# Encoder layer: SwiGLU blocks around gated attention and Fourier mixing, 256 tokens

A Trainium2 kernel in Tile, and a series of changes to it. Each change is traced through the code, then its result is given.

The layer runs a SwiGLU block, a mixing stage with attention and a Fourier branch, and a second SwiGLU block over 256 tokens of width 2048. `split` divides fp32 operands into F32R parts `hi` and `lo`, and `mm3` multiplies them with three matmuls. In `ffn`, weight pieces are loaded into `wraw` or `b8`, split into slots of `wring` or `b8`, and queued in a `Line`, which calls each step's `ready` ahead of its `use`. There VectorE, ScalarE and TensorE keep code order under `manual_schedule`, while semaphores and slot releases follow from the recorded accesses. `last_rows` then finishes the block, normalises, and forms the first column products of the next stage from `w_next`, with VectorE in fixed order.

## The inputs

The reference program's inputs, by name, type and shape:

~~~text
x: float32 [1, 256, 2048]
ffn1_pre_g: float32 [1, 2048]
ffn1_w_gate: float32 [1, 2048, 5632]
ffn1_w_up: float32 [1, 2048, 5632]
ffn1_w_down: float32 [1, 5632, 2048]
ffn1_post_g: float32 [1, 2048]
mix_pre_g: float32 [1, 2048]
w_in: float32 [1, 2048, 8192]
b_gate: float32 [1, 2, 2048]
q_norm_g: float32 [1, 128]
k_norm_g: float32 [1, 128]
w_attn_o: float32 [1, 2048, 2048]
w_fourier: float32 [1, 1024, 2048]
w_out: float32 [1, 2048, 2048]
mix_post_g: float32 [1, 2048]
ffn2_pre_g: float32 [1, 2048]
ffn2_w_gate: float32 [1, 2048, 5632]
ffn2_w_up: float32 [1, 2048, 5632]
ffn2_w_down: float32 [1, 5632, 2048]
ffn2_post_g: float32 [1, 2048]
~~~

## The kernel

This version passes the check below. Parts that the changes do not touch are left out, as marked.

~~~python
import math
from contextlib import ExitStack
import numpy as np
import concourse.bass as bass
import concourse.tile as tile
from concourse import mybir
from concourse._compat import with_exitstack
F32 = mybir.dt.float32
F32R = mybir.dt.float32r
BF16 = mybir.dt.bfloat16
I32 = mybir.dt.int32
AF = mybir.ActivationFunctionType
ALU = mybir.AluOpType
AX = mybir.AxisListType
P = 128
D = 2048
S = 256
NT = S // P
KD = D // P
F = 5632
NB = 512
CK = 4
CW = CK * NB
HD = 128
NH = 16
NKV = 4
GROUPS = 8
GH = GROUPS // 2
HW = 64
OW = GH * (HW - 1)
PO = 2 * (HW - 1)
NS = 2 * GH
EW = OW + NS
NYR = 72
EPS = 1e-6
QSCALE = HD ** -0.5
WP = 2
RAW_BUFS = 5
RING = 6
RING_B8 = 2
RAW_B8 = (0, 2, 4, 6)
SPARE = (None, None, "chunk", "u")
SPARE_NEXT = ("b8", None, None, None)
B8 = 12
PLAIN = 2
BY_SEVEN = (0, 1, 2, 4, 5, 6)
CH = 3
WARM = 8
F_AHEAD = 4
BY_POOL = ()
@with_exitstack
def encoder_layer(
    ctx: ExitStack,
    tc: tile.TileContext,
    x, xgT,
    f1_gate, f1_up, f1_gu, f1_down, f1_post,
    mix_pre, w_in, w_f, b_gate, q_g, k_g, w_ao, w_fo, w_fn, w_out, mix_post,
    f2_pre, f2_gate, f2_up, f2_gu, f2_down, f2_post,
    rope_cos, rope_sin, dft_pos, dft_ch, dft_ones, dft_mid, ident_in,
    out,
):
    nc = tc.nc
    pool = lambda name, bufs, **k: ctx.enter_context(tc.tile_pool(name=name, bufs=bufs, **k))
    const = pool("const", 1)
    wraw = pool("wraw", RAW_BUFS)
    wring = pool("wring", RING)
    b8 = pool("b8", B8)
    chunk = pool("chunk", CH)
    wk = pool("wk", 8)
    xpool = pool("xpool", 3)
    sm = pool("sm", 8)
    pmm = pool("pmm", 5, space=bass.MemoryType.PSUM)
    ptr = pool("ptr", 3, space=bass.MemoryType.PSUM)
    V, A, T = nc.vector, nc.scalar, nc.tensor
    def load(dst, src):
        nc.sync.dma_start(dst, src)
    def big(name, dt=F32, shape=None):
        return b8.tile(shape or [P, D], dt, tag="b8", name=name)
    def work(name, shape=None):
        return wk.tile(shape or [P, NB], F32, tag="wk", name=name)
    def workr(name, shape=None):
        return wk.tile(shape or [P, NB], F32R, tag="wk", name=name)
    def small(name, n):
        if n < 4:
            return sm.tile([P, n], F32, tag="sm" + str(n), name=name)
        return sm.tile([P, 5], F32, tag="sm5", name=name)[:, 0:n]
    latest = {}
    def split(hi, lo, src):
        a = A.activation(hi, src, AF.Copy)
        v = V.tensor_tensor(out=lo, in0=src, in1=hi.bitcast(F32), op=ALU.subtract)
        latest["A"], latest["V"] = a.ins, v.ins
    def mm3(ps, lh, ll, rh, rl, first, last, onto=False):
        T.matmul(ps, lh, rh, start=first, stop=False, skip_group_check=onto)
        T.matmul(ps, lh, rl, start=False, stop=False, skip_group_check=onto)
        return T.matmul(ps, ll, rh, start=False, stop=last, skip_group_check=onto)
    ident = const.tile([P, P], F32, name="ident")
    def piece(src, k0, n, pools=None):
        shape, part = [P, WP, NB], slice(0, n)
        raw = wraw.tile(shape, F32, tag="raw", name="raw")[:, part, :]
        load(raw, src.rearrange("p (k c) -> p k c", k=CK)[:, k0:k0 + n, :])
        pl, th, tl = pools or (wring, "hi", "lo")
        hi = pl.tile(shape, F32R, tag=th, name="whi")[:, part, :]
        lo = pl.tile(shape, F32R, tag=tl, name="wlo")[:, part, :]
        split(hi, lo, raw)
        return [(hi[:, k, :], lo[:, k, :]) for k in range(n)]
    def pieces(src, spare=None):
        whole = {}
        def part(k0):
            if spare in (None, "chunk"):
                return piece(src, k0, WP, (chunk, "ch_hi", "ch_lo") if spare else None)
            if not whole:
                for c in ("h", "l"):
                    shape = [P, CK, NB]
                    whole[c] = big("w" + c, F32R, shape)
            raw = wraw.tile([P, WP, NB], F32, tag="raw", name="raw")
            load(raw[:], src.rearrange("p (k c) -> p k c", k=CK)[:, k0:k0 + WP, :])
            hi, lo = (whole[c][:, k0:k0 + WP, :] for c in "hl")
            split(hi, lo, raw[:])
            return [(hi[:, j, :], lo[:, j, :]) for j in range(WP)]
        return [lambda k0=k0: part(k0) for k0 in range(0, CK, WP)]
    def weights(src, spare=None):
        return [t for load_part in pieces(src, spare) for t in load_part()]
    def rsqrt_steps(ssq, n, inv, name, mult=1.0, pre=None):
        up = (8.0 / 3.0 / mult) ** 2
        a, y, t, w, q, z, t2, w2, r = (small(name + c, n) for c in "aytwqzuvr")
        i = sm.tile([P, n], I32, tag="smi" + str(n), name=name + "i")
# ... lines 127 to 141 left out
    def rsqrt(*args, **kw):
        for r, _ in rsqrt_steps(*args, **kw):
            pass
        return r
    def transpose4(src, hi_dst, lo_dst):
        pt = ptr.tile([P, 4, P], F32, tag="tr", name="pt")
        for j in range(4):
            T.transpose(pt[:, j, :], src[:, j * P:(j + 1) * P], ident[:])
        split(hi_dst, lo_dst, pt[:])
    def new_chunk(name):
        return (chunk.tile([P, 4, S], F32R, tag="ch_hi", name=name + "h"),
                chunk.tile([P, 4, S], F32R, tag="ch_lo", name=name + "l"))
    def new_u(t):
        return tuple(big(f"u{c}{t}", F32R, [P, KD, P]) for c in "hl")
    def col_block(u, w, nb, between=(), at=()):
        at = list(at)
        ps = [pmm.tile([P, NB], F32, tag="mm", name="pc") for _ in range(NT)]
# ... lines 159 to 175 left out
    def row_part(ch, wt, t, cb, y, first=False, part=slice(0, NB), onto=False):
        ps = pmm.tile([P, NB], F32, tag="mm", name="pr")[:, part]
# ... lines 178 to 189 left out
        return mm
    def row_block(ch, w, rb, y, first, between=(), inside={}):
        for cb in range(D // NB):
            wt = weights(w[rb, cb])
            if cb < len(between) and between[cb]:
                with tc.issue_after(mm.ins):
                    between[cb]()
            for t in range(NT):
                if (cb, t) in inside:
                    with tc.issue_after(mm.ins):
                        inside[cb, t]()
                mm = row_part(ch, wt, t, cb, y, first)
    def row_blocks(chs, w, rb, y, between=()):
        for cb in range(D // NB):
# ... lines 204 to 206 left out
            ps = [pmm.tile([P, NB], F32, tag="mm", name="pr") for _ in range(NT)]
# ... lines 208 to 216 left out
    def last_rows(ch, w, rb, y, norm, nxt=None, w_next=None):
        ws = [weights(w[rb, cb], spare=SPARE[cb]) for cb in range(D // NB)]
        def row(t, cb):
            mm, ps = row_part(ch, ws[cb], t, cb, y, onto=True)
            norm.block(t, cb, ps)
            return mm
# ... lines 223 to 238 left out
        def give(t, *bs):
            for b in bs:
                norm.add(t, b)
            for b in bs:
                nxt.times(t, b)
        def turn_behind(mm, t, *bs):
            with tc.issue_after(mm.ins):
                for b in bs:
                    nxt.turn(t, b)
        ps = [pmm.tile([P, NB], F32, tag="mm", name="pc") for _ in range(NT)]
        def col(t, kg):
            for k in range(kg * CK, kg * CK + CK):
                hi, lo = wn[k // WP][k % WP]
                mm = mm3(ps[t][:], nxt.u[t][0][:, k, :], nxt.u[t][1][:, k, :], hi, lo, k == 0, k == KD - 1)
            return mm
        def more(kg, i):
            wn.append(parts[kg][i]())
        with tc.manual_schedule(engines={mybir.EngineType.DVE}):
# ... lines 257 to 272 left out
            def in_chain():
                yield
                more(2, 1)
                yield
                yield
                turn_behind(mm, 0, 3)
            norm.scale(1, beside=in_chain())
            col(0, 1)
            more(3, 0)
            give(1, 0)
            more(3, 1)
            mm = col(0, 2)
            turn_behind(mm, 1, 0)
# ... lines 286 to 294 left out
    def bcast(src, name):
        g = big(name)
        load(g[:], src.partition_broadcast(P))
        return g
    def cbs(a, cb):
        return a[:, cb * NB:(cb + 1) * NB]
    class PostNorm:
        def __init__(self, y, h, g_post, half, store=None):
            self.y, self.h, self.g, self.half, self.store = y, h, g_post, half, store
            ends = [0, 512, 1024, 1536, 1792, D] if store else range(0, D + 1, NB)
            self.parts = [(a, b - a) for a, b in zip(ends, ends[1:])]
            self.ssq = [small(f"ssq{t}", len(self.parts)) for t in range(NT)]
            self.pre, self.c = {}, {}
        def part(self, a, i):
            lo, n = self.parts[i]
            return a[:, lo:lo + n]
        def block(self, t, i, ps):
            y = self.part(self.y[t], i)
            junk = work("junk", [P, self.parts[i][1]])
            sq = A.activation(junk[:], ps, AF.Square, accum_out=self.ssq[t][:, i:i + 1])
            if self.store:
                A.activation(y, ps, AF.Copy)
                nc.gpsimd.tensor_tensor(out=y, in0=y, in1=self.part(self.g, i), op=ALU.mult)
                return
            m = V.tensor_tensor(out=y, in0=ps, in1=self.part(self.g, i), op=ALU.mult)
            tc.add_manual_dep(m.ins, sq.ins.name, mybir.DependencyInfo(mybir.DependencyClass.Sync, mybir.DependencyReason.DATA),
                              reason="one reader of a PSUM bank at a time")
        def sums(self, t):
            up = (8.0 / 3.0 / self.half) ** 2
            tot = small("tot", 1)
            V.tensor_reduce(out=tot[:], in_=self.ssq[t][:, 0:len(self.parts) - 1], axis=AX.X, op=ALU.add)
            self.pre[t] = small("pre", 1)
            V.tensor_scalar(out=self.pre[t][:], in0=tot[:], scalar1=up / D, scalar2=EPS * up, op0=ALU.mult, op1=ALU.add)
        def scale(self, t, beside=()):
            beside = iter(beside)
            last = self.ssq[t][:, len(self.parts) - 1:len(self.parts)]
            for self.c[t], _ in rsqrt_steps(last, 1, 1.0 / D, "c", self.half, pre=self.pre[t][:]):
                next(beside, None)
            for _ in beside:
                pass
        def add(self, t, i):
            h = self.part(self.h[t], i)
            V.scalar_tensor_tensor(out=h, in0=self.part(self.y[t], i), scalar=self.c[t][:, 0:1], in1=h,
                                   op0=ALU.mult, op1=ALU.add)
            if self.store:
                self.store(t, *self.parts[i])
    class NextInput:
        def __init__(self, y, h, g_pre):
            self.y, self.h, self.g = y, h, g_pre
            self.u, self.rs, self.ssq = {}, {}, {}
        def times(self, t, b):
            eng = nc.gpsimd if (t, b) in BY_POOL else V
            eng.tensor_tensor(out=cbs(self.y[t], b), in0=cbs(self.h[t], b), in1=cbs(self.g, b), op=ALU.mult)
        def turn(self, t, b):
            if t not in self.u:
                self.u[t] = new_u(t)
            bs = slice(4 * b, 4 * b + 4)
            transpose4(cbs(self.y[t], b), self.u[t][0][:, bs, :], self.u[t][1][:, bs, :])
        def finish(self):
            self.squares(1)
            for _ in zip(self.root(0), self.root(1)):
                pass
        def squares(self, t):
            self.ssq[t] = small("ssn", 4)
            for b in range(4):
                junk = work("junk")
                A.activation(junk[:], cbs(self.h[t], b), AF.Square, accum_out=self.ssq[t][:, b:b + 1])
        def root(self, t):
            tot = small("tot", 1)
            yield V.tensor_reduce(out=tot[:], in_=self.ssq[t][:], axis=AX.X, op=ALU.add)
            for self.rs[t], _ in rsqrt_steps(tot[:], 1, 1.0 / D, f"r{t}"):
                yield
    class Forms:
        def __init__(self, u, rs):
            self.u, self.rs, self.seven, self.plain = u, rs, {}, {}
            self.rooms, self.used, self.size, self.full = [], 0, 0, 0
        def put(self, src):
            out, n = [], src.shape[1]
            while len(out) < n:
                if self.used == self.size:
                    self.full += 1
                    if self.full <= 3:
                        self.rooms, self.used, self.size = [big("f" + c, F32R, [P, KD, P]) for c in "hl"], 0, KD
                    else:
                        rest = xpool.tile([P, 4, P], F32R, tag="xt", name="frest")
                        self.rooms, self.used, self.size = [rest[:, 0:2, :], rest[:, 2:4, :]], 0, 2
                a = len(out)
                m = min(n - a, self.size - self.used)
                hi, lo = (r[:, self.used:self.used + m, :] for r in self.rooms)
                split(hi, lo, src[:, a:a + m, :])
                out += [(hi[:, i, :], lo[:, i, :]) for i in range(m)]
                self.used += m
            return out
        def rows(self):
            pt = ptr.tile([P, NT, P], F32, tag="tr", name="pt")
            for t in range(NT):
                b = work("b", [P, P])
                V.tensor_scalar(out=b[:], in0=ident[:], scalar1=0.0, scalar2=self.rs[t][:, 0:1], op0=ALU.mult, op1=ALU.add)
                T.transpose(pt[:, t, :], b[:], ident[:])
            self.r = work("r", [P, S])
            A.activation(self.r[:], pt[:].rearrange("p t c -> p (t c)"), AF.Copy)
        def chunk(self, kg):
            ks = slice(kg * CK, (kg + 1) * CK)
            a = chunk.tile([P, CK, S], F32, tag="ch_hi", name="un")
            for t in range(NT):
                V.tensor_tensor(out=a[:, :, t * P:(t + 1) * P], in0=self.u[t][0][:, ks, :].bitcast(F32),
                                in1=self.u[t][1][:, ks, :].bitcast(F32), op=ALU.add)
            V.tensor_tensor(out=a[:], in0=a[:], in1=self.r[:].unsqueeze(1).to_broadcast([P, CK, S]), op=ALU.mult)
            for q in range(CK // 2):
                pair = kg * CK // 2 + q
                if pair in BY_SEVEN:
                    f = chunk.tile([P, 7, P], F32, tag="ch_lo", name="sf")
                    k0, k1 = 2 * q, 2 * q + 1
                    a11, a12, a21, a22 = a[:, k0, 0:P], a[:, k1, 0:P], a[:, k0, P:S], a[:, k1, P:S]
                    A.activation(f[:, 0:2, :], a[:, k0:k1 + 1, 0:P], AF.Copy)
                    A.activation(f[:, 2, :], a22, AF.Copy, scale=-1.0)
                    V.tensor_tensor(out=f[:, 3, :], in0=a21, in1=a22, op=ALU.add)
                    V.tensor_tensor(out=f[:, 4, :], in0=f[:, 3, :], in1=a11, op=ALU.subtract)
                    V.tensor_tensor(out=f[:, 5, :], in0=a11, in1=a21, op=ALU.subtract)
                    V.tensor_tensor(out=f[:, 6, :], in0=a12, in1=f[:, 4, :], op=ALU.subtract)
                    self.seven[pair] = self.put(f[:])
                else:
                    four = self.put(a[:, 2 * q:2 * q + 2, :].rearrange("p k (t c) -> p (k t) c", t=NT))
                    for i in range(2):
                        self.plain[2 * pair + i] = four[NT * i:NT * i + NT]
    turn = {"n": 0, "more": False}
    def ring(src):
        n = src.shape[1]
        i = turn["n"] = (turn["n"] + 1) % (RING + RING_B8)
        if turn["more"] and i % 4 == 1:
            both = big("w2", F32R, [P, 2, WP, NB])
            hi, lo = both[:, 0], both[:, 1]
        else:
            hi = wring.tile([P, WP, NB], F32R, tag="hi", name="whi")
            lo = wring.tile([P, WP, NB], F32R, tag="lo", name="wlo")
        split(hi[:, 0:n, :], lo[:, 0:n, :], src)
        return [(hi[:, i, :], lo[:, i, :]) for i in range(n)]
    def raw_piece(src, i):
        raw = wraw.tile([P, WP, NB], F32, tag="raw", name="raw")
        load(raw[:], src.rearrange("p (i k c) -> p i k c", k=WP, c=NB)[:, i])
        return raw
    class Line:
        def __init__(self):
            self.queue, self.held = [], False
        def feed(self, ready, use, *then, hold=False):
            while len(self.queue) >= RING + RING_B8 * turn["more"]:
                self.next()
            self.queue.append([ready, use, then, hold])
            if not self.held:
                self.prepare()
        def prepare(self):
            for step in self.queue:
                if step[0]:
                    weights, step[0] = step[0](), None
                    step[1] = lambda use=step[1], weights=weights: use(weights)
        def next(self):
            if self.queue[0][0]:
                self.prepare()
            _, use, then, self.held = self.queue.pop(0)
            use()
            for work_ in then:
                work_()
        def end(self):
            while self.queue:
                self.next()
    def swiglu(line, forms, w, hs):
        ps, begun, x = {}, set(), {}
        def mul(n, a, b, last=False):
            if n not in ps:
                ps[n] = ptr.tile([P, NB], F32, tag="tr", name="pc") if n in ("p5", "p7", "p1") else                     pmm.tile([P, NB], F32, tag="mm", name="pc")
            mm3(ps[n][:], *a, *b, n not in begun, last)
            begun.add(n)
        def raw(pair, i):
            return raw_piece(w[pair // 2], pair % 2 * 2 + i)
        def plain(pair, i, *then, hold=False):
            def use(b):
                for t in range(NT):
                    for j in range(2):
                        k = 2 * pair + j
                        mul("gu"[i] + str(t), forms.plain[k][t], b[j], k == KD - 1)
            line.feed(lambda: ring(raw(pair, i)[:]), use, *then, hold=hold)
        def minus(out, a, b):
            V.tensor_tensor(out=out, in0=a, in1=b, op=ALU.subtract)
        def add(out, a, b):
            if out not in x:
                x[out] = work(out)
            V.tensor_tensor(out=x[out][:], in0=ps[a][:], in1=x[b][:], op=ALU.add)
        def copy():
            x["x1"] = work("x1")
            A.activation(x["x1"][:], ps["p1"][:], AF.Copy)
        def silu(t):
            g = x["x" + "13"[t]]
            A.activation(g[:], g[:], AF.Silu)
        def times(t):
            g, up = x["x" + "13"[t]], x["x" + "25"[t]]
            V.tensor_tensor(out=up[:], in0=up[:], in1=g[:], op=ALU.mult)
            hs.append(up)
        def seven(pair, between=None, *then):
            a11, a12, na22, s1, s2, s3, s4 = forms.seven[pair]
            end = pair == BY_SEVEN[-1]
            h = {}
            def first():
                t = chunk.tile([P, WP, NB], F32, tag=("ch_hi", "ch_lo")[BY_SEVEN.index(pair) % 2], name="t13")
                if turn["more"] and pair in RAW_B8:
                    four = big("raw4", F32, [P, 2 * WP, NB])
                    load(four[:], w[pair // 2].rearrange("p (i k c) -> p i k c", i=2, c=NB)[:, pair % 2])
                    ra, rb = four[:, 0:WP, :], four[:, WP:, :]
                    minus(t[:], four[:, 1:3, :], ra)
                else:
                    ra, rb = raw(pair, 0), raw(pair, 1)
                    minus(t[:, 0, :], ra[:, 1, :], ra[:, 0, :])
                    minus(t[:, 1, :], rb[:, 0, :], ra[:, 1, :])
                h.update(ra=ra, rb=rb, t=t)
                b = ring(rb[:])
                minus(ra[:, 1, :], rb[:, 0, :], t[:, 0, :])
                return b
            def second():
                b = ring(h["t"][:])
                minus(h["t"][:, 0, :], h["ra"][:, 1, :], h["rb"][:, 1, :])
                return b
            def two(n, a, m, b, last):
                def use(ws):
                    mul(n, a, ws[0], last)
                    mul(m, b, ws[1], last)
                return use
            line.feed(first, two("u0", s4, "g0", a12, False))
            line.feed(second, two("p5", s1, "p7", s3, end), hold=end)
            if between:
                between()
            line.feed(lambda: ring(h["ra"][:]), two("p1", a11, "p6", s2, end), *then[0:2], hold=end)
            line.feed(lambda: ring(h["t"][:, 0:1, :]), lambda ws: mul("g1", na22, ws[0]), *then[2:], hold=end)
        sums = [copy, lambda: add("x2", "p6", "x1"), lambda: add("x3", "p7", "x2"), lambda: add("x2", "p5", "x2"),
                lambda: add("x5", "p5", "x3")]
        gates = [lambda: add("x1", "g0", "x1"), lambda: add("x3", "g1", "x3"), lambda: silu(0), lambda: silu(1)]
        ups = [lambda: add("x2", "u0", "x2"), lambda: times(0), lambda: add("x5", "u1", "x5"), lambda: times(1)]
        for kg in range(KD // CK):
            a, b = 2 * kg, 2 * kg + 1
            if kg == KD // CK - 1:
                seven(a, None, *sums)
                plain(b, 0, *gates, hold=True)
                plain(b, 1, *ups)
            elif b in BY_SEVEN:
                seven(a)
                seven(b)
            else:
                seven(a, lambda: plain(b, 0))
                plain(b, 1)
    def row_line(line, ch, w, rb, y, way, ahead):
        rooms = {(0, 0): (ptr, "tr"), (1, 0): (ptr, "tr"), (1, 1): (ptr, "tr")} if way != "set" else {}
        for cb in range(D // NB):
            ps = []
            def use(b, i, cb=cb, ps=ps):
                if i == 0:
                    if cb in ahead:
                        ahead[cb]()
                    for t in range(NT):
                        pool, tag = rooms.get((cb, t), (pmm, "mm"))
                        ps.append(pool.tile([P, NB], F32, tag=tag, name="pr"))
                for t in range(NT):
                    for j in range(WP):
                        k = i * WP + j
                        mm3(ps[t][:], ch[0][:, k, t * P:(t + 1) * P], ch[1][:, k, t * P:(t + 1) * P], *b[j],
                            k == 0, k == CK - 1)
            def out(t, cb=cb, ps=ps):
                dst = cbs(y[t], cb)
                if way == "set":
                    A.activation(dst, ps[t][:], AF.Copy)
                elif way == "dma":
                    part = work("part")
                    A.activation(part[:], ps[t][:], AF.Copy)
                    nc.gpsimd.dma_start(dst, part[:], accum_op=ALU.add)
                else:
                    V.tensor_tensor(out=dst, in0=ps[t][:], in1=dst, op=ALU.add)
            for i in range(CK // WP):
                line.feed(lambda i=i, cb=cb: ring(raw_piece(w[rb, cb], i)[:]), lambda b, i=i, use=use: use(b, i),
                          *([lambda t=t, out=out: out(t) for t in range(NT)] if i == CK // WP - 1 else []))
    def ffn(u, rs, wg, wu, wgu, wd, yname, tail, gate0, w_next=None, early=()):
        nblk = F // NB
        forms = Forms(u, rs)
        def turn_h(ch, hs):
            for t in range(NT):
                ts = slice(t * P, (t + 1) * P)
                transpose4(hs[t], ch[0][:, :, ts], ch[1][:, :, ts])
        chs = []
        for f in range(PLAIN):
            if f == 0:
                pg = gate0()
                pu = col_block(u, wu, 0, between=early)
            else:
                pg = col_block(u, wg, f, between=[forms.rows, lambda: forms.chunk(0), lambda: forms.chunk(1)])
                pu = col_block(u, wu, f, between=[lambda: forms.chunk(2)])
            hs = []
            for t in range(NT):
                sg = work("sg")
                A.activation(sg[:], pg[t][:], AF.Silu, scale=rs[t][:, 0:1])
                h = work("h")
                V.scalar_tensor_tensor(out=h[:], in0=pu[t][:], scalar=rs[t][:, 0:1], in1=sg[:],
                                       op0=ALU.mult, op1=ALU.mult)
                hs.append(h)
            chs.append(new_chunk("hT"))
            if f == 0:
                turn_h(chs[0], hs)
        y = [big(yname + str(t)) for t in range(NT)]
        line = Line()
        with tc.manual_schedule(engines={mybir.EngineType.DVE, mybir.EngineType.Activation, mybir.EngineType.PE}):
            for f in range(PLAIN, nblk + 1):
                if f == nblk:
                    norm, nxt = tail(y)
                def ahead(hs=hs, f=f):
                    chs.append(new_chunk("hT")) if f > PLAIN else None
                    turn_h(chs[-1], hs)
                before = {D // NB - 1: ahead}
                if f == PLAIN:
                    before[0] = lambda: forms.chunk(KD // CK - 1)
                way = "set" if f == PLAIN else "dma" if f < nblk else "add"
                row_line(line, chs[-1] if f > PLAIN else chs[0], wd, f - 2, y, way, before)
                if f < nblk:
                    hs = []
                    turn["more"] = f < nblk - 1
                    swiglu(line, forms, wgu[f - PLAIN], hs)
            line.end()
        return last_rows(chs[-1], wd, nblk - 1, y, norm, nxt, w_next), nxt
    warm = small("warm", 1)
    V.memset(warm[:], 0.0)
    A.activation(warm[:], warm[:], AF.Silu)
    zero = wk.tile([P, NB], BF16, tag="wk", name="zero")
    V.memset(zero[:], 0.0)
    idle = [pmm.tile([P, NB], F32, tag="mm", name="idle") for _ in range(5)]
    for i in range(WARM):
        T.matmul(idle[i % 5][:], zero[:, 0:P], zero[:], start=True, stop=True)
    u = [new_u(t) for t in range(NT)]
    h, rs = {}, {}
    def gate0():
        ps = [pmm.tile([P, NB], F32, tag="mm", name="pc") for _ in range(NT)]
        for kk, n in [(0, 1), (1, 1)] + [(k, 2) for k in range(2, KD, 2)]:
            wt = piece(f1_gate[0, kk // CK], kk % CK, n)
            xt = xpool.tile([P, 2, S + 1], F32, tag="xt", name="xt")[:, 0:n, :]
            load(xt, xgT[:, kk:kk + n, :])
            xv = xt[:, :, 0:S].rearrange("p k (t c) -> p k t c", t=NT)
            for k in range(n):
                for t in range(NT):
                    uh, ul = u[t][0][:, kk + k, :], u[t][1][:, kk + k, :]
                    A.activation(uh, xv[:, k, t, :], AF.Copy, scale=xt[:, k, S:S + 1])
                    V.scalar_tensor_tensor(out=ul, in0=xv[:, k, t, :], scalar=xt[:, k, S:S + 1],
                                           in1=uh.bitcast(F32), op0=ALU.mult, op1=ALU.subtract)
                    mm3(ps[t][:], uh, ul, *wt[k], kk + k == 0, kk + k == KD - 1)
            if kk == 8:
                load(ident[:], ident_in)
        return ps
    def root_of_x(t):
        xt = big(f"x{t}")
        load(xt[:], x[t * P:(t + 1) * P, :])
        junk = big("junk8")
        ssq = small("ssx", 1)
        A.activation(junk[:], xt[:], AF.Square, accum_out=ssq[:])
        rs[t] = rsqrt(ssq[:], 1, 1.0 / D, f"r{t}")
    def tail(y):
        for t in range(NT):
            h[t] = big(f"h{t}")
            load(h[t][:], x[t * P:(t + 1) * P, :])
        g_post, g_pre = bcast(f1_post, "gpost1"), bcast(mix_pre, "gpre1")
        return PostNorm(y, h, g_post, 0.5), NextInput(y, h, g_pre)
    pk, nxt = ffn(u, rs, f1_gate, f1_up, f1_gu, f1_down, "y", tail, gate0, w_in[4],
                  early=[lambda t=t: root_of_x(t) for t in range(NT)])
    u, rs = nxt.u, nxt.rs
    spill = [nc.dram_tensor(f"h_spill{t}", [P, D], F32, kind="Internal").ap() for t in range(NT)]
    for t in range(NT):
        load(spill[t], h[t][:])
    gq, gk = work("gq", [P, HD]), work("gk", [P, HD])
    load(gq[:], q_g.partition_broadcast(P))
    load(gk[:], k_g.partition_broadcast(P))
    rc, rsn = work("rc", [P, NT, HD]), work("rsn", [P, NT, HD])
    load(rc[:], rope_cos)
    load(rsn[:], rope_sin)
    tabs = {}
    def tables():
        for nm, g in (("q", gq), ("k", gk)):
            gc = const.tile([P, NT, HD], F32, name="gc" + nm)
            gs = const.tile([P, NT, HD], F32, name="gs" + nm)
# ... lines 674 to 708 left out
    o0 = const.tile([P, KD], F32, name="o0")
    dcol = const.tile([P, GROUPS // 2 + 1], F32, name="dcol")
    def fold_tokens(b):
# ... lines 712 to 716 left out
        for n, src in enumerate((e, o)):
            pt = ptr.tile([P, 4, P], F32, tag="tr", name="pt")
# ... lines 719 to 723 left out
    def turn_k(t):
        ts = slice(t * P, (t + 1) * P)
        transpose4(kro[t], kT[:, 0, :, ts], kT[:, 1, :, ts])
    def constant(src, n):
        raw = work("draw", [P, n])
        load(raw[:], src)
        return raw
    WE, WO = P + 2, P
    dps = const.tile([P, 2, WE + WO], F32R, name="dps")
    split(dps[:, 0, :], dps[:, 1, :], constant(dft_pos, WE + WO)[:])
    dcs = const.tile([P, 2, 2 * P], F32R, name="dcs")
    split(dcs[:, 0, :], dcs[:, 1, :], constant(dft_ch, 2 * P)[:])
    odd = const.tile([P, WE], F32R, name="odd")
    A.activation(odd[:], constant(dft_ones[:, 0:WE], WE)[:], AF.Copy)
    first = const.tile([P, P], F32R, name="first")
    A.activation(first[:], constant(dft_ones[:, WE:WE + P], P)[:], AF.Copy)
    alt = xpool.tile([P, GROUPS // 2, NYR], F32R, tag="xt", name="alt")
    A.activation(alt[:].rearrange("p a b -> p (a b)"), constant(dft_ones[:, WE + P:], GROUPS // 2 * NYR)[:], AF.Copy)
    mid = xpool.tile([NS, 2 * P + 2 * NYR], F32R, tag="xt", name="mid")
# ... lines 743 to 746 left out
    z2 = xpool.tile([P, 2, EW], F32, tag="xt", name="zs")
    zs = [z2[:, b, :] for b in range(2)]
    pfold = {}
    def add_on_the_way(dst, src):
        nc.gpsimd.dma_start(dst, src, accum_op=ALU.add)
    def load_f(k):
        raw = chunk.tile([P, 2, NB], F32, tag=("ch_hi", "ch_lo")[k % 2], name="fraw")
        src = w_f[k].rearrange("p (b c) -> p b c", b=2)
        load(raw[:], src)
        add_on_the_way(raw[:, :, 0:OW], src[:, :, EW:NB])
        fraw[k] = raw
    def fold_f(k):
        if k == 0:
            pfold[0] = pmm.tile([P, NB], F32, tag="mm", name="pe")
            pfold[1] = ptr.tile([P, NB], F32, tag="tr", name="pe")
# ... lines 762 to 767 left out
        hi = wring.tile([P, 2, NB], F32R, tag="hi", name="whi")
        lo = wring.tile([P, 2, NB], F32R, tag="lo", name="wlo")
# ... lines 770 to 781 left out
        if k == KD - 1:
            fs.extend(chunk.tile([P, 2, NB], F32R, tag="ch_" + c, name="f" + c[0]) for c in ("hi", "lo"))
# ... lines 784 to 786 left out
    def folds_at(n):
        now = [folds.pop(0) for _ in range(n)]
        return [(1 + i * KD // n, lambda k=k: fold_f(k)) for i, k in enumerate(now)]
    foT = []
    def fourier_positions(b):
        zh, zl = workr("zh", [P, EW]), workr("zl", [P, EW])
        split(zh[:], zl[:], zs[b])
        pa = ptr.tile([P, NB], F32, tag="tr", name="pa")
# ... lines 795 to 803 left out
        po = ptr.tile([P, NB], F32, tag="tr", name="pa")
# ... lines 805 to 814 left out
    def fourier_channels(b, i, a):
        (ah, al), (oh, ol) = a
        j = 2 * b + i
        if j == 0:
            foT.append(new_chunk("foT"))
            pmid[0] = ptr.tile([P, NB], F32, tag="tr", name="pn")
        pb = ptr.tile([P, NB], F32, tag="tr", name="pb")
# ... lines 822 to 840 left out
    mids = const.tile([NYR, P], F32R, name="mids")
    def fourier_parts():
        held = {}
        def positions(b):
            held[b] = fourier_positions(b)
        return [lambda: positions(0), lambda: fourier_channels(0, 0, held[0]), lambda: fourier_channels(0, 1, held[0]),
                lambda: positions(1), lambda: fourier_channels(1, 0, held[1]), lambda: fourier_channels(1, 1, held[1])]
    def turn_q(ch, q, t):
        ts = slice(t * P, (t + 1) * P)
        transpose4(q[t], ch[0][:, :, ts], ch[1][:, :, ts])
    def attn_scores(j, ch, t, ps):
# ... lines 852 to 854 left out
        for hh in range(2):
            sc = ptr.tile([P, 2, S], F32, tag="tr", name="sc")
# ... lines 857 to 872 left out
    def attn_parts(j, ps, ch):
        held, po = [], {}
        def turn_p(hh, i):
            pt = ptr.tile([P, NT, S], F32, tag="tr", name="pt")
            for kt in range(NT):
                for t in range(NT):
                    T.transpose(pt[:, kt, t * P:(t + 1) * P], ps[t, hh][:, i, kt * P:(kt + 1) * P], ident[:])
            ph, pl = workr("ph", [P, NT, S]), workr("pl", [P, NT, S])
            split(ph[:], pl[:], pt[:])
            return ph, pl
        def values(hh, i, ph, pl):
            if i == 0:
                po[hh] = ptr.tile([P, 2, S], F32, tag="tr", name="po")
            js = slice(j * HD, (j + 1) * HD)
            for kt in range(NT):
                mm3(po[hh][:, i, :], vs[:, 0, kt, js], vs[:, 1, kt, js], ph[:, kt, :], pl[:, kt, :], kt == 0, kt == NT - 1)
            if i == 1:
                split(ch[0][:, 2 * hh:2 * hh + 2, :], ch[1][:, 2 * hh:2 * hh + 2, :], po[hh][:])
        def part(n):
            new = turn_p(*divmod(n, 2)) if n < 4 else None
            if n > 0:
                values(*divmod(n - 1, 2), *held.pop())
            held.append(new)
        return [lambda n=n: part(n) for n in range(5)]
    def gate(nb, dst, cb, between=(), at=()):
        ps = col_block(u, w_in, nb, between=between, at=at)
        bg = work("bg")
        load(bg[:], b_gate[:, (nb - 6) * NB:(nb - 5) * NB].partition_broadcast(P))
        for t in range(NT):
            z = work("z")
            V.scalar_tensor_tensor(out=z[:], in0=ps[t][:], scalar=rs[t][:, 0:1], in1=bg[:], op0=ALU.mult, op1=ALU.add)
            A.activation(cbs(dst[t], cb), z[:], AF.Sigmoid)
    ready = {}
    def fourier_weights(cb):
        acc = xpool.tile([P, NB], F32, tag="xt", name="acc")
        nraw, wn = xpool.tile([P, NB], F32, tag="xt", name="nraw"), workr("wn")
# ... lines 909 to 912 left out
        for j in range(4):
            raw = wraw.tile([P, 2, NB], F32, tag="raw", name="raw")
# ... lines 915 to 918 left out
            hi = wring.tile([P, 2, NB], F32R, tag="hi", name="whi")
            lo = wring.tile([P, 2, NB], F32R, tag="lo", name="wlo")
# ... lines 921 to 928 left out
    def fourier_out(cb):
        acc, nraw, wn, forms = ready.pop(cb)
        pe, po = (pmm.tile([P, NB], F32, tag="mm", name="pf") for _ in range(2))
# ... lines 932 to 965 left out
    def merged(cb):
        mT.append(new_chunk("mT"))
        for t in range(NT):
            m = work("m")
            V.tensor_tensor(out=m[:], in0=cbs(yA[t], cb), in1=cbs(zA[t], cb), op=ALU.mult)
            V.tensor_tensor(out=m[:], in0=m[:], in1=cbs(mB[t], cb), op=ALU.add)
            ts = slice(t * P, (t + 1) * P)
            transpose4(m, mT[cb][0][:, :, ts], mT[cb][1][:, :, ts])
# ... lines 974 to 1010 left out
    spill2 = [nc.dram_tensor(f"h2_spill{t}", [P, D], F32, kind="Internal").ap() for t in range(NT)]
    h3 = {}
    def finish():
        nxt.finish()
        for t in range(NT):
            load(spill2[t], h2[t][:])
    def store(t, lo, n):
        nc.sync.dma_start(out[t * P:(t + 1) * P, lo:lo + n], h3[t][:, lo:lo + n])
    def tail(y):
        for t in range(NT):
            h3[t] = big(f"h3{t}")
            load(h3[t][:], spill2[t])
        return PostNorm(y, h3, bcast(f2_post, "gpost3"), 0.5, store), None
    ffn(nxt.u, nxt.rs, f2_gate, f2_up, f2_gu, f2_down, "yf", tail, lambda: pg, early=[finish])
_OUTS = [((S, D), "float32")]
def _constants():
# ... lines 1027 to 1029 left out
    col = np.tile(np.arange(64, dtype=f32), rows)
# ... lines 1031 to 1069 left out
def _mirror(a):
    return np.concatenate([a[:P + 1], a[:P:-1]], 0)
def _f_parts(w):
    w = w.reshape(KD, P, 2, GH, P)
    lead = w.shape[:3]
    parts = [w[..., 1:HW].reshape(*lead, -1), w[..., 0], w[..., HW], w[..., :HW:-1].reshape(*lead, -1)]
    return np.ascontiguousarray(np.concatenate(parts, -1)).reshape(KD, P, 2 * NB)
def _fo_parts(w):
    w = w.reshape(GROUPS // 2, 2, P, D // NB, NB)
    mirror = np.concatenate([np.zeros_like(w[:, :, 0:1]), w[:, :, :HW:-1]], 2)
    a = np.stack([w[:, :, 0:HW], mirror], 0).reshape(2, GROUPS // 2, P, D // NB, NB)
    a = np.ascontiguousarray(a.transpose(3, 1, 2, 0, 4)).reshape(D // NB, GROUPS // 2, P, 2 * NB)
    n = np.zeros((D // NB, NYR, NB), w.dtype)
    mid = w[:, :, HW].reshape(GROUPS, D // NB, NB).transpose(1, 0, 2)
    for at in (0, 32, 64):
        n[:, at:at + GROUPS] = mid
    return a, n
def _cols(w):
    k, n = w.shape
    return np.ascontiguousarray(
        w.reshape(k // (CK * P), CK, P, n // NB, NB).transpose(3, 0, 2, 1, 4)).reshape(n // NB, k // (CK * P), P, CW)
def _pairs(g, u):
    cut = lambda w: w[:, PLAIN * NB:].reshape(KD // 2, 2, P, -1, NB).transpose(3, 0, 1, 2, 4)
    g, u = cut(g), cut(u)
    out = np.stack([g[:, :, 0], g[:, :, 1], u[:, :, 0], u[:, :, 1]], 3)
    for q in BY_SEVEN:
        out[:, q] = np.stack([g[:, q, 0], u[:, q, 0], u[:, q, 1], g[:, q, 1]], 2)
    out = out.reshape(-1, KD // CK, 2, P, 4 * NB).transpose(0, 1, 3, 2, 4)
    return np.ascontiguousarray(out).reshape(-1, KD // CK, P, 2 * CW)
def _rows(w):
    k, n = w.shape
    return np.ascontiguousarray(
        w.reshape(k // (CK * P), CK, P, n // NB, NB).transpose(0, 3, 2, 1, 4)).reshape(k // (CK * P), n // NB, P, CW)
def kernel(**inputs):
# ... lines 1104 to 1133 left out
    for name, a in arrays.items():
        feeds["in_" + name] = a
        args[name] = nc.dram_tensor("in_" + name, a.shape, mybir.dt.from_np(a.dtype), kind="ExternalInput").ap()
    args["out"] = nc.dram_tensor("out_0_dram", (S, D), F32, kind="ExternalOutput").ap()
# ... lines 1138 to 1142 left out
~~~

## The check

Each version is built for the chip and then run in the instruction-level simulator with its race detector on. The run must end, and the outputs must be finite and agree with the reference within bounds. A version can fail by a data race (a PSUM bank conflict among them), a semaphore race, a deadlock, NaN or inf, wrong values, a read of memory that it has not written, or a refusal by the build. The simulator fills memory that was never written with NaN and refuses most reads of bytes that still belong to an earlier tile. Tile gives a tile its slot at its first write; tiles of one tag take their slots in the order in which the code first writes them, while other ready work may be reordered; a deadlock over slots is found when the kernel is built.

## Change 1, to the kernel above

~~~diff
--- before.py
+++ after.py
@@ -47,7 +47,7 @@
 CH = 3
 WARM = 8
 F_AHEAD = 4
-BY_POOL = ()
+BY_POOL = ((0, 1), (1, 0))
 @with_exitstack
 def encoder_layer(
     ctx: ExitStack,
~~~

`BY_POOL` now lists two blocks, so `NextInput.times` issues the multiplies for `(0, 1)` and `(1, 0)` on GpSimd instead of VectorE. Two things are to be checked: whether each GpSimd multiply runs after `norm.add` has read `y` and updated `h`, and before `transpose4` reads `y`, and whether the fixed VectorE order in `last_rows` can always advance while it depends on those multiplies.

`give` calls `norm.add(t, b)` for its blocks and then `nxt.times(t, b)`. In the first `ffn` `PostNorm` gets no `store`, so `self.parts` holds four spans of 512 and `norm.add` covers exactly the block that `cbs` names: it reads `y` and writes `h` on VectorE. `times` reads that `h` and overwrites that `y`, and `turn` hands the same block to `transpose4`. The diff moves no call. Dependencies come from the accesses in code order, so the multiply waits for `norm.add`, and the transposes wait for the multiply. All operands are `b8` tiles in SBUF; the Trainium skill's page "GPSIMD Engine Reference" bars this engine from PSUM, not from SBUF.

`manual_schedule` in `last_rows` fixes VectorE alone. VectorE meets the multiply through the subtraction in `transpose4`, which needs the transposes, which need the multiply, which needs `norm.add`. That add stands earlier in the same VectorE order, and the multiply writes a tile that already has its slot. Every link points backward, so the order advances and the values are unchanged.

Verdict: it passes the check.

Result: the version passed the check.

## Change 2, on top of change 1

~~~diff
--- before.py
+++ after.py
@@ -343,8 +343,7 @@
             self.y, self.h, self.g = y, h, g_pre
             self.u, self.rs, self.ssq = {}, {}, {}
         def times(self, t, b):
-            eng = nc.gpsimd if (t, b) in BY_POOL else V
-            eng.tensor_tensor(out=cbs(self.y[t], b), in0=cbs(self.h[t], b), in1=cbs(self.g, b), op=ALU.mult)
+            V.tensor_tensor(out=cbs(self.y[t], b), in0=cbs(self.h[t], b), in1=cbs(self.g, b), op=ALU.mult)
         def turn(self, t, b):
             if t not in self.u:
                 self.u[t] = new_u(t)
@@ -418,7 +417,8 @@
                     for i in range(2):
                         self.plain[2 * pair + i] = four[NT * i:NT * i + NT]
     turn = {"n": 0, "more": False}
-    def ring(src):
+    late = []
+    def ring(src, later=False):
         n = src.shape[1]
         i = turn["n"] = (turn["n"] + 1) % (RING + RING_B8)
         if turn["more"] and i % 4 == 1:
@@ -427,8 +427,18 @@
         else:
             hi = wring.tile([P, WP, NB], F32R, tag="hi", name="whi")
             lo = wring.tile([P, WP, NB], F32R, tag="lo", name="wlo")
-        split(hi[:, 0:n, :], lo[:, 0:n, :], src)
+        if later:
+            A.activation(hi[:], src, AF.Copy)
+            late.append((lo, src, hi))
+        else:
+            split(hi[:, 0:n, :], lo[:, 0:n, :], src)
         return [(hi[:, i, :], lo[:, i, :]) for i in range(n)]
+    def low_parts(after):
+        while late:
+            lo, src, hi = late.pop(0)
+            op = nc.gpsimd.tensor_tensor(out=lo[:], in0=src, in1=hi[:].bitcast(F32), op=ALU.subtract)
+            tc.add_manual_dep(op.ins, after.name, mybir.DependencyInfo(mybir.DependencyClass.Sync, mybir.DependencyReason.DATA),
+                              reason="beside sums that read PSUM")
     def raw_piece(src, i):
         raw = wraw.tile([P, WP, NB], F32, tag="raw", name="raw")
         load(raw[:], src.rearrange("p (i k c) -> p i k c", k=WP, c=NB)[:, i])
@@ -478,7 +488,7 @@
         def add(out, a, b):
             if out not in x:
                 x[out] = work(out)
-            V.tensor_tensor(out=x[out][:], in0=ps[a][:], in1=x[b][:], op=ALU.add)
+            return V.tensor_tensor(out=x[out][:], in0=ps[a][:], in1=x[b][:], op=ALU.add).ins
         def copy():
             x["x1"] = work("x1")
             A.activation(x["x1"][:], ps["p1"][:], AF.Copy)
@@ -523,7 +533,7 @@
                 between()
             line.feed(lambda: ring(h["ra"][:]), two("p1", a11, "p6", s2, end), *then[0:2], hold=end)
             line.feed(lambda: ring(h["t"][:, 0:1, :]), lambda ws: mul("g1", na22, ws[0]), *then[2:], hold=end)
-        sums = [copy, lambda: add("x2", "p6", "x1"), lambda: add("x3", "p7", "x2"), lambda: add("x2", "p5", "x2"),
+        sums = [copy, lambda: low_parts(add("x2", "p6", "x1")), lambda: add("x3", "p7", "x2"), lambda: add("x2", "p5", "x2"),
                 lambda: add("x5", "p5", "x3")]
         gates = [lambda: add("x1", "g0", "x1"), lambda: add("x3", "g1", "x3"), lambda: silu(0), lambda: silu(1)]
         ups = [lambda: add("x2", "u0", "x2"), lambda: times(0), lambda: add("x5", "u1", "x5"), lambda: times(1)]
@@ -566,7 +576,8 @@
                 else:
                     V.tensor_tensor(out=dst, in0=ps[t][:], in1=dst, op=ALU.add)
             for i in range(CK // WP):
-                line.feed(lambda i=i, cb=cb: ring(raw_piece(w[rb, cb], i)[:]), lambda b, i=i, use=use: use(b, i),
+                line.feed(lambda i=i, cb=cb: ring(raw_piece(w[rb, cb], i)[:], later=way == "dma" and (cb, i) in BY_POOL),
+                          lambda b, i=i, use=use: use(b, i),
                           *([lambda t=t, out=out: out(t) for t in range(NT)] if i == CK // WP - 1 else []))
     def ffn(u, rs, wg, wu, wgu, wd, yname, tail, gate0, w_next=None, early=()):
         nblk = F // NB
@@ -596,23 +607,26 @@
                 turn_h(chs[0], hs)
         y = [big(yname + str(t)) for t in range(NT)]
         line = Line()
+        end = []
         with tc.manual_schedule(engines={mybir.EngineType.DVE, mybir.EngineType.Activation, mybir.EngineType.PE}):
             for f in range(PLAIN, nblk + 1):
-                if f == nblk:
-                    norm, nxt = tail(y)
                 def ahead(hs=hs, f=f):
                     chs.append(new_chunk("hT")) if f > PLAIN else None
                     turn_h(chs[-1], hs)
                 before = {D // NB - 1: ahead}
+                if f == nblk:
+                    before[1] = lambda: end.extend(tail(y))
                 if f == PLAIN:
                     before[0] = lambda: forms.chunk(KD // CK - 1)
+                turn["more"] = PLAIN <= f - 1 < nblk - 1
                 way = "set" if f == PLAIN else "dma" if f < nblk else "add"
                 row_line(line, chs[-1] if f > PLAIN else chs[0], wd, f - 2, y, way, before)
                 if f < nblk:
                     hs = []
-                    turn["more"] = f < nblk - 1
+                    turn["more"] = True
                     swiglu(line, forms, wgu[f - PLAIN], hs)
             line.end()
+        norm, nxt = end
         return last_rows(chs[-1], wd, nblk - 1, y, norm, nxt, w_next), nxt
     warm = small("warm", 1)
     V.memset(warm[:], 0.0)
~~~

`NextInput.times` returns to VectorE, two row pieces per middle block defer their `lo` to GpSimd through `late`, and `tail` and `turn["more"]` are set at new points. Two things are to be checked: whether `low_parts` writes every deferred `lo` before the `mm3` that reads it is issued, and whether the `b8` slots suffice for `w2`, `raw4` and the tiles of `tail` in their new order.

With `turn["more"]` True the queue holds eight steps. `swiglu` ends with four steps of pair 6 and two of pair 7. When row step (0, 1) is fed, these six and (0, 0) stand before it and `held` is False, so its piece enters `late`. Feeding (1, 0) pops pair 6's first step, whose `hold` is False, and the second piece enters. Two feeds later the third step is popped, and its `low_parts` writes both `lo`. Four more pops precede the `use` of (0, 1), so both `mm3` groups are traced after the writes and wait for them. This holds for f = 3 to 10; no other block defers.

`b8` has 12 slots. `forms.chunk(3)` is the last reader of `u`. In `swiglu`, `Forms` takes six slots and `y` two; eight consecutive `ring` calls make two `w2`, and one `raw4` is live: 11. `tail` runs in the `use` of (1, 0) at f = 11, when every `swiglu` step has been popped and `ring` uses only `wring`. Its tiles, at most four, join `y`, so the slots suffice.

Verdict: it passes the check.

Result: the version passed the check.

## Change 3, on top of change 2

~~~diff
--- before.py
+++ after.py
@@ -48,6 +48,7 @@
 WARM = 8
 F_AHEAD = 4
 BY_POOL = ((0, 1), (1, 0))
+ONTO = 2
 @with_exitstack
 def encoder_layer(
     ctx: ExitStack,
@@ -549,36 +550,42 @@
             else:
                 seven(a, lambda: plain(b, 0))
                 plain(b, 1)
-    def row_line(line, ch, w, rb, y, way, ahead):
-        rooms = {(0, 0): (ptr, "tr"), (1, 0): (ptr, "tr"), (1, 1): (ptr, "tr")} if way != "set" else {}
+    def row_line(line, ch, w, rb, y, first, ahead):
+        rooms = {(0, 0): (ptr, "tr"), (1, 0): (ptr, "tr"), (1, 1): (ptr, "tr")} if not first else {}
+        ps = {}
+        def onto(cb):
+            return cb >= ONTO and not first
+        def place(cb, t):
+            pool, tag = rooms.get((cb, t), (pmm, "mm"))
+            ps[cb, t] = pool.tile([P, NB], F32, tag=tag, name="pr")
+        def use(b, cb, i):
+            if i == 0 and cb in ahead:
+                ahead[cb]()
+            for t in range(NT):
+                if i == 0 and not onto(cb):
+                    place(cb, t)
+            if i == 1 and cb + 2 < D // NB and onto(cb + 2):
+                for t in range(NT):
+                    place(cb + 2, t)
+                    A.activation(ps[cb + 2, t][:], cbs(y[t], cb + 2), AF.Copy)
+            for t in range(NT):
+                for j in range(WP):
+                    k = i * WP + j
+                    mm3(ps[cb, t][:], ch[0][:, k, t * P:(t + 1) * P], ch[1][:, k, t * P:(t + 1) * P], *b[j],
+                        k == 0 and not onto(cb), k == CK - 1, onto(cb))
+        def out(t, cb):
+            dst = cbs(y[t], cb)
+            if first or onto(cb):
+                A.activation(dst, ps[cb, t][:], AF.Copy)
+            else:
+                part = work("part")
+                A.activation(part[:], ps[cb, t][:], AF.Copy)
+                nc.gpsimd.dma_start(dst, part[:], accum_op=ALU.add)
         for cb in range(D // NB):
-            ps = []
-            def use(b, i, cb=cb, ps=ps):
-                if i == 0:
-                    if cb in ahead:
-                        ahead[cb]()
-                    for t in range(NT):
-                        pool, tag = rooms.get((cb, t), (pmm, "mm"))
-                        ps.append(pool.tile([P, NB], F32, tag=tag, name="pr"))
-                for t in range(NT):
-                    for j in range(WP):
-                        k = i * WP + j
-                        mm3(ps[t][:], ch[0][:, k, t * P:(t + 1) * P], ch[1][:, k, t * P:(t + 1) * P], *b[j],
-                            k == 0, k == CK - 1)
-            def out(t, cb=cb, ps=ps):
-                dst = cbs(y[t], cb)
-                if way == "set":
-                    A.activation(dst, ps[t][:], AF.Copy)
-                elif way == "dma":
-                    part = work("part")
-                    A.activation(part[:], ps[t][:], AF.Copy)
-                    nc.gpsimd.dma_start(dst, part[:], accum_op=ALU.add)
-                else:
-                    V.tensor_tensor(out=dst, in0=ps[t][:], in1=dst, op=ALU.add)
             for i in range(CK // WP):
-                line.feed(lambda i=i, cb=cb: ring(raw_piece(w[rb, cb], i)[:], later=way == "dma" and (cb, i) in BY_POOL),
-                          lambda b, i=i, use=use: use(b, i),
-                          *([lambda t=t, out=out: out(t) for t in range(NT)] if i == CK // WP - 1 else []))
+                line.feed(lambda i=i, cb=cb: ring(raw_piece(w[rb, cb], i)[:], later=not first and (cb, i) in BY_POOL),
+                          lambda b, cb=cb, i=i: use(b, cb, i),
+                          *([lambda t=t, cb=cb: out(t, cb) for t in range(NT)] if i == CK // WP - 1 else []))
     def ffn(u, rs, wg, wu, wgu, wd, yname, tail, gate0, w_next=None, early=()):
         nblk = F // NB
         forms = Forms(u, rs)
@@ -619,8 +626,7 @@
                 if f == PLAIN:
                     before[0] = lambda: forms.chunk(KD // CK - 1)
                 turn["more"] = PLAIN <= f - 1 < nblk - 1
-                way = "set" if f == PLAIN else "dma" if f < nblk else "add"
-                row_line(line, chs[-1] if f > PLAIN else chs[0], wd, f - 2, y, way, before)
+                row_line(line, chs[-1] if f > PLAIN else chs[0], wd, f - 2, y, f == PLAIN, before)
                 if f < nblk:
                     hs = []
                     turn["more"] = True
~~~

`row_line` now copies `y` into PSUM for column blocks from `ONTO` on, accumulates onto it, and selects deferred pieces by `not first`. Two things are to be checked: whether every `lo` put in `late`, the last block's included, is written by `low_parts` before its `mm3`, and whether the written-bits under each seeded `pmm` tile are set so that `mm3` adds to the copy.

At f = 11 `first` is False, so (0, 1) and (1, 0) are deferred. With `turn["more"]` False the queue holds six: feeding (0, 1) pops pair 6's second step, whose `hold` leaves the piece unprepared, and feeding (1, 0) pops the third, whose `low_parts` finds `late` empty. Both pieces enter `late` when (2, 1) is fed; the next `low_parts` stands in the second `ffn`. So neither `lo` is written before its `mm3`, and both `hi` keep their slots until that later subtraction.

Seeded tiles lie in `pmm`, whose banks `row_line` and `swiglu` write over all 512 columns; by the Trainium skill's page "PSUM — Partial Sum Buffer" the bits stay set and `mm3` adds.

The build meets the slots first. Two of six `hi` slots in `wring` are stuck. In `last_rows`, groups 1 and 2 of `w_next` take four, and `more(3, 0)` finds none. Those four also serve `ps[1]`, whose `nxt.u[1]` needs `give(1, 0)`; VectorE's fixed order puts that behind the subtraction of `more(3, 0)`, which waits for its `hi`. The second `ffn` needs their result, so the circle closes.

Verdict: it deadlocks.

Result: the version deadlocked.

~~~text
DeadlockException: Deadlock detected!
Tile whi_6349 (needed by I-6351, InstActivation from kernel.py::90) is waiting for a slot of tag 'hi' of pool 'wring' (bufs=6); all of that tag's slots are held by whi_5819, whi_5824, whi_6142, whi_6253, whi_6285, whi_6316.
Tile raw_6524 (needed by I-6525, InstDMACopy from kernel.py::77) is waiting for a slot of tag 'raw' (without tag= or offset=, a tile's tag is its name) of pool 'wraw' (bufs=5); all of that tag's slots are held by raw_5817, raw_5822, raw_6347, raw_6355, raw_6518.
Tile fraw_7201 (needed by I-7202, InstDMACopy from kernel.py::77) is waiting for a slot of tag 'ch_hi' of pool 'chunk' (bufs=3); all of that tag's slots are held by fraw_6762, fraw_6768, fraw_7087.
[cut]
~~~

## Change 4, on top of change 2

~~~diff
--- before.py
+++ after.py
@@ -343,7 +343,8 @@
             self.y, self.h, self.g = y, h, g_pre
             self.u, self.rs, self.ssq = {}, {}, {}
         def times(self, t, b):
-            V.tensor_tensor(out=cbs(self.y[t], b), in0=cbs(self.h[t], b), in1=cbs(self.g, b), op=ALU.mult)
+            eng = nc.gpsimd if (t, b) in BY_POOL else V
+            eng.tensor_tensor(out=cbs(self.y[t], b), in0=cbs(self.h[t], b), in1=cbs(self.g, b), op=ALU.mult)
         def turn(self, t, b):
             if t not in self.u:
                 self.u[t] = new_u(t)
~~~

`NextInput.times` again issues the blocks listed in `BY_POOL` on GpSimd, while `row_line` uses the same tuple to choose deferred weight pieces. Two things are to be checked: whether each GpSimd multiply is ordered after `norm.add` on the same `h` and `y` and before `transpose4`, and whether the fixed VectorE order in `last_rows` can advance past the work that depends on those multiplies.

`norm.add(1, 0)` reads block 0 of `y[1]` and updates block 0 of `h[1]` on VectorE. `give(1, 0)` then calls `nxt.times(1, 0)`, which reads that `h` and writes that `y`; the printed `turn_behind(mm, 1, 0)` follows, and its `transpose4` reads `y` on TensorE. The accesses give a read after write on `h`, a write after read on `y`, and a read after write on `y`. With the multiply on GpSimd each of them crosses engines and gets a semaphore wait. `times` takes `BY_POOL` as (t, b) and `row_line` as (cb, i), so neither use alters the other.

`last_rows` fixes the order of VectorE only. `late` is empty when it starts: the last deferred pair belongs to f = 10 and is written by the `low_parts` of f = 9's `swiglu`, before `line.end()` returns. The multiply therefore waits for a loaded `g` and an add that stands earlier on VectorE. There VectorE waits for it through the transposes and the later subtraction in `split`. No link points forward, so the order advances.

Verdict: it passes the check.

Result: the version passed the check.

## Change 5, on top of change 2

~~~diff
--- before.py
+++ after.py
@@ -576,7 +576,7 @@
                 else:
                     V.tensor_tensor(out=dst, in0=ps[t][:], in1=dst, op=ALU.add)
             for i in range(CK // WP):
-                line.feed(lambda i=i, cb=cb: ring(raw_piece(w[rb, cb], i)[:], later=way == "dma" and (cb, i) in BY_POOL),
+                line.feed(lambda i=i, cb=cb: ring(raw_piece(w[rb, cb], i)[:], later=way != "set" and (cb, i) in BY_POOL),
                           lambda b, i=i, use=use: use(b, i),
                           *([lambda t=t, out=out: out(t) for t in range(NT)] if i == CK // WP - 1 else []))
     def ffn(u, rs, wg, wu, wgu, wd, yname, tail, gate0, w_next=None, early=()):
~~~

The condition for deferring a piece's `lo` widens from `way == "dma"` to `way != "set"`, so the row block with way `"add"` defers its two pieces as well. Two things are to be checked: whether those pieces enter `late` before the last `low_parts` call, given the queue length and `held` in `Line`, and whether each deferred `lo` is written before its `mm3` reads it.

`nblk` is 11, so `way` is `"add"` only at f = 11, where `turn["more"]` is False and the queue holds six. Eight steps stand in it: two of pair 5, four of pair 6, two of pair 7. Feeding (0, 0) pops three, up to pair 6's first. Feeding (0, 1) pops the second, whose `hold` skips `prepare`; feeding (1, 0) pops the third and runs `low_parts` on an empty `late`. `held` ends with pair 7's last step, at the feed of (2, 1), and only then do both pieces join `late`.

This `ffn` has no further `low_parts`, so `mm3` reads each `lo` before any writer: a second fault. The build stops over slots. The second `ffn`'s subtraction, tied behind a sum there, still needs both `hi`, so two of six `hi` slots of `wring` stay taken. In `last_rows` groups 1 and 2 of `w_next` take four, and `more(3, 0)` needs another. Those four also serve `ps[1]` through `nxt.u[1]`, which needs `give(1, 0)`, fixed on VectorE behind the subtraction of `more(3, 0)`. That waits for its `hi`: a deadlock.

Verdict: it deadlocks.

Result: the version deadlocked.

~~~text
DeadlockException: Deadlock detected!
Tile whi_6369 (needed by I-6371, InstActivation from kernel.py::89) is waiting for a slot of tag 'hi' of pool 'wring' (bufs=6); all of that tag's slots are held by whi_5851, whi_5856, whi_6162, whi_6273, whi_6305, whi_6336.
Tile raw_6544 (needed by I-6545, InstDMACopy from kernel.py::76) is waiting for a slot of tag 'raw' (without tag= or offset=, a tile's tag is its name) of pool 'wraw' (bufs=5); all of that tag's slots are held by raw_5849, raw_5854, raw_6367, raw_6375, raw_6538.
Tile fraw_7221 (needed by I-7222, InstDMACopy from kernel.py::76) is waiting for a slot of tag 'ch_hi' of pool 'chunk' (bufs=3); all of that tag's slots are held by fraw_6782, fraw_6788, fraw_7107.
[cut]
~~~
